# A change to a kernel

A Trainium2 kernel in raw Bass. Each change is traced through the code before it is run; then its result is given, and at the end why.

## The inputs

From the reference program:

~~~python
D_MODEL = 1024
BATCH = 1
SEQ = 512
DEPTH = 1
DSA_PATTERNS = ((128, 1), (512, 4), (2048, 16))
DSA_GROUPS = 3
DSA_HEADS = 8
DSA_HEAD_DIM = 64
DSA_WIDTH = DSA_HEADS * DSA_HEAD_DIM
DSA_BLOCK = 128
ROPE_THETA = 10000.0
GDN_HEADS = 8
GDN_KEY_DIM = 64
GDN_VAL_DIM = 64
GDN_K_WIDTH = GDN_HEADS * GDN_KEY_DIM
GDN_V_WIDTH = GDN_HEADS * GDN_VAL_DIM
GDN_CONV = 4
GDN_CHUNK = 64
NORM_EPS = 1e-6
IN_SIZES = (
    DSA_GROUPS * 3 * DSA_WIDTH,
    DSA_WIDTH,
    2 * GDN_K_WIDTH + GDN_V_WIDTH,
    GDN_V_WIDTH,
    GDN_HEADS,
    GDN_HEADS,
    D_MODEL,
    D_MODEL,
)
IN_WIDTH = sum(IN_SIZES)
GRID_W = 64
CTX_LEN = 256
HEAD_DIM = D_MODEL // 16
A_HEADS = 4
B_HEADS = 4
C_HEADS = 8
A_WIDTH = A_HEADS * HEAD_DIM
B_WIDTH = B_HEADS * HEAD_DIM
C_WIDTH = C_HEADS * HEAD_DIM
MIX_WIDTH = A_WIDTH + B_WIDTH + C_WIDTH
HGRN_CHUNK = 16
HGRN_F_FLOOR = 1e-20
RWKV_W_RANK = 64
RWKV_A_RANK = 64
RWKV_G_RANK = 128
RWKV_LN_EPS = 64e-5
NA_WIN_ROWS = 8
NA_WIN_COLS = 16
def setup_inputs(seed=0):
    out = dict(first_inputs(seed))
    for name, value in second_inputs(seed + 1).items():
        if name != "x":
            out[name + "_2"] = value
    return out
def setup_inputs(seed=0):
    import zlib
    import numpy as np
    out = dict(_drawn_inputs(seed))
    spreads = {}
    factors = {'gdn_norm_w': 3.034,
     'ctx_2': 13.748,
     'norm1_gain_2': 8.0,
     'norm2_gain_2': 37.808,
     'b_ada_2': 2.973,
     'hgrn_gn_gain_2': 64.0,
     'rwkv_w_up_2': 30.384,
     'rwkv_a0_2': 8.0,
     'rwkv_kk_scale_2': 200.0,
     'rwkv_k_a_2': 8.0,
     'rwkv_ln_gain_2': 200.0,
     'rwkv_ln_bias_2': 200.0,
     'na_q_gain_2': 64.0,
     'na_k_gain_2': 64.0,
     'na_rpb_2': 200.0,
     'b_router_group_2': 64.0,
     'b_router_expert_2': 64.0,
     'c_ctx_2': 6.438,
     'rwkv_w0_2': 8.0}
    for name, (base, spread) in spreads.items():
        noise = np.random.default_rng([zlib.crc32(name.encode()), seed]).standard_normal(out[name].shape)
        drawn = base * np.exp(spread * noise) if base else spread * noise
        out[name] = jnp.asarray(drawn.astype(out[name].dtype))
    for name, factor in factors.items():
        out[name] = (out[name] * factor).astype(out[name].dtype)
    return out
~~~

## The kernel

This version passes the check below. Parts that the changes do not touch are left out, as marked.

~~~python
import math
from contextlib import ExitStack
import numpy as np
import concourse.bass as bass
from concourse import mybir
F32 = mybir.dt.float32
ALU = mybir.AluOpType
ACT = mybir.ActivationFunctionType
AX = mybir.AxisListType
P = 128
S = 512
CTX = 256
T2 = CTX + S
D = 1024
KD = D // P
TT = S // P
TC = T2 // P
CT = CTX // P
HD = 64
# ... lines 20 to 31 left out
        self.segs, self.values = segs, values
class Chain:
    def __init__(self, eng, sem):
        self.eng, self.sem, self.n = eng, sem, 0
# ... lines 36 to 41 left out
    turn = 0
# ... lines 43 to 54 left out
        s.sem = dict(zip(names, self.handles))
# ... lines 56 to 64 left out
class Program:
    def __init__(self, sems, **engines):
        self.sems, self.engines = list(sems), engines
def in_turn(*parts, over=None, start=0.0):
    total = over or start + sum(share for share, prog in parts)
    spans, at = [], start
    for share, prog in parts:
        spans.append((at / total, share / total, prog))
        at += share
    computing = [[e for e in prog.engines if e != "sync"] for lo, share, prog in spans]
    sems = [f"{i}_{n}" for i, (lo, share, prog) in enumerate(spans) for n in prog.sems]
    sems += ["ended"] if len(spans) > 1 else []
    def run(engine):
        def body(eng, sem):
            for i, (lo, share, prog) in enumerate(spans):
                if engine not in prog.engines:
                    continue
                yield lo
                if i:
                    eng.wait_ge(sem["ended"], sum(len(c) for c in computing[:i]))
                for at in prog.engines[engine](eng, {n: sem[f"{i}_{n}"] for n in prog.sems}):
                    yield lo + at * share
                if i < len(spans) - 1 and engine in computing[i]:
                    eng.drain().then_inc(sem["ended"], 1)
        return body
    return Program(sems, **{e: run(e) for e in sorted({e for lo, share, prog in spans for e in prog.engines})})
def follow(*parts):
    total = sum(share for share, prog in parts)
    spans, at = [], 0.0
# ... lines 94 to 108 left out
        self.ring, self.tiles, self.at = ring, tiles, 0
        self.landed = [nc.alloc_semaphore(f"landed{i}") for i in range(self.N)]
        self.used = nc.alloc_semaphore("used")
# ... lines 112 to 114 left out
    def weights(self, g, k):
        return self.ring[:, g % self.N, k * P:(k + 1) * P]
# ... lines 117 to 126 left out
        at, i, g = min(waiting)
        waiting.remove((at, i, g))
        after = next(g, None)
        if after is not None:
            waiting.append((max(at, after), i, g))
LOG_EXP, LOG, SIGMOID, SILU = "natural_log_exp_and_others", "natural_log", "sigmoid_and_others", "silu_and_others"
def weave(nc, name, *programs, table=None):
    with Stage(nc, name, *[f"{i}_{n}" for i, prog in enumerate(programs) for n in prog.sems]) as st:
        sems = [{n: st.sem[f"{i}_{n}"] for n in prog.sems} for i, prog in enumerate(programs)]
        def begin(engine, eng):
            woven([prog.engines[engine](eng, sem) for prog, sem in zip(programs, sems) if engine in prog.engines])
        @st.block.sync
        def _(sync):
            begin("sync", sync)
        @st.block.tensor
        def _(pe):
            begin("tensor", pe)
        @st.block.vector
        def _(dve):
            begin("vector", dve)
        @st.block.scalar
        def _(act):
            if table is not None:
                act.preload_act_table_set(table)
            begin("scalar", act)
        @st.block.gpsimd
        def _(pool):
            begin("gpsimd", pool)
# ... lines 155 to 157 left out
def projection(nc, K, h, tiles, banks, emptied=None):
    n, first, ws = len(tiles), K.stream.take(len(tiles)), K.stream
    def place(t, out):
        bank, at, width = out[0], out[1], out[2]
        return K.psum[:, banks[2 * (t % 2) + bank], at:at + width]
    def tensor(eng, sem):
        left = sem["emptied"] if emptied is None else emptied
# ... lines 165 to 180 left out
        left = sem["emptied"] if emptied is None else emptied
# ... lines 182 to 189 left out
    return Program(["emptied"] if emptied is None else [], sync=ws.requests(first, n), tensor=tensor, scalar=scalar)
# ... lines 191 to 226 left out
                eng.wait_ge(sem["used"], k - 1)
            nc.scalar.activation(K.tmp[:, k % 2], x[:, k], ACT.Square).then_inc(sem["squared"], 1)
        yield 0.45
        eng.wait_ge(sem["used"], KD)
# ... lines 231 to 240 left out
            nc.tensor.matmul(K.psum[:, 0], K.ones, K.tmp[:, k % 2], start=(k == 0), stop=(k == KD - 1)).then_inc(sem["used"], 1)
# ... lines 242 to 251 left out
    rstd = K.rstd[:, slot, :n_tok]
    nc.scalar.activation(rstd, K.psum[:, bank, :n_tok], ACT.Ln, scale=1.0 / D, bias=K.eps).then_inc(sem["rooted"], 1)
    eng.wait_ge(sem["rooted"], done + 1)
    nc.scalar.activation(rstd, rstd, ACT.Exp, scale=-0.5).then_inc(sem["rooted"], 1)
# ... lines 256 to 265 left out
                eng.wait_ge(sem["used"], k - 1)
            nc.scalar.activation(square[:, k % 2], ctx[:, k], ACT.Square).then_inc(sem["squared"], 1)
        yield 0.6
        eng.wait_ge(sem["used"], KD)
# ... lines 270 to 274 left out
            nc.tensor.matmul(K.psum[:, bank, :CTX], K.ones, square[:, k % 2], start=(k == 0), stop=(k == KD - 1)).then_inc(sem["used"], 1)
# ... lines 276 to 292 left out
                eng.wait_ge(sem["used"], k - 1)
            nc.scalar.activation(K.tmp[:, k % 2], x[:, k], ACT.Square).then_inc(sem["squared"], 1)
        eng.wait_ge(sem["used"], KD)
# ... lines 296 to 303 left out
            nc.tensor.matmul(K.psum[:, banks[1]], K.ones, K.tmp[:, k % 2], start=(k == 0), stop=(k == KD - 1)).then_inc(sem["used"], 1)
# ... lines 305 to 317 left out
    bank = lambda k: 2 + k % NB
# ... lines 319 to 373 left out
def roped(nc, K, h, out, cos, sin, banks):
    n, quarter, ws = 24, HD // 2, K.stream
    first = ws.take(n)
# ... lines 377 to 381 left out
        for at in requests(eng, sem):
# ... lines 383 to 388 left out
                eng.wait_ge(sem["emptied"], t - 3)
# ... lines 390 to 392 left out
    def vector(eng, sem):
        for t in range(n):
# ... lines 395 to 400 left out
            ps = K.psum[:, banks[t % 4]]
# ... lines 402 to 404 left out
            nc.vector.tensor_tensor(out[:, t], ps, cos[0], ALU.mult).then_inc(sem["emptied"], 1)
            eng.wait_ge(sem["emptied"], t + 1)
# ... lines 407 to 410 left out
def values(nc, K, h, v, z, banks):
    ws, parts, groups = K.stream, KD // 2, 3
    n, nz = parts * groups, 4
    first = ws.take(n + nz)
    def tensor(eng, sem):
# ... lines 416 to 422 left out
                    eng.wait_ge(sem["emptied"], TT * (g - 1) + u + 1)
# ... lines 424 to 430 left out
        for t in range(nz):
# ... lines 432 to 434 left out
            eng.wait_ge(sem["emptied"], TT * (groups - 1) + t + 1)
# ... lines 436 to 438 left out
    def scalar(eng, sem):
        for g in range(groups):
            yield (parts * (g + 1) - 0.4) / (n + nz)
            for u in range(TT):
# ... lines 443 to 446 left out
                nc.scalar.activation(v[:, g, u], K.psum[:, banks[u]], ACT.Copy).then_inc(sem["emptied"], 1)
        for t in range(nz):
            yield (n + t + 1.1) / (n + nz)
# ... lines 450 to 456 stand in the diff
            yield t / nt
            if t >= nb:
                eng.wait_ge(sem["read"], t - nb + 1)
            nc.tensor.matmul(K.psum[:, banks[t % nb], :n], K.rot, x, start=True, stop=True).then_inc(sem["rotated"], 1)
    def vector(eng, sem):
        for t, x in enumerate(tiles):
            yield (t + 0.5) / nt
            eng.wait_ge(sem["rotated"], t + 1)
            nc.vector.tensor_tensor(K.tmp[:, t % 2, :n], K.psum[:, banks[t % nb], :n], sin, ALU.mult).then_inc(sem["read"], 1)
# ... lines 466 to 476 stand in the diff
    chunks_of = []
    for p, pair in enumerate(pairs):
        n_keys = len(pair[0].values)
        chunks_of.append([(par, j, min(4, n_keys - j), j // 4 % 2) for par in range(2) for j in range(0, n_keys, 4)])
    flat = [ch for group in chunks_of for ch in group]
    first = [sum(len(g) for g in chunks_of[:p]) for p in range(n_pairs + 1)]
    def by(who, n):
        return sum(ch[3] == who for ch in flat[:n])
    steps = n_pairs + 2
    def tensor(eng, sem):
        def score(p, g):
# ... lines 488 to 490 left out
            for par in range(2):
                q, k, n, col, mask = pairs[p][par].segs[g]
                m = nc.tensor.matmul(K.psum[:, sbanks[2 * (u % 2) + par], :n], q, k, start=True, stop=True)
            m.then_inc(sem["scored"], 1)
# ... lines 495 to 505 stand in the diff
            n_keys = len(pairs[p][0].values)
            eng.wait_ge(sem["copied_act"], by(0, first[p + 1]))
            eng.wait_ge(sem["copied_dve"], by(1, first[p + 1]))
            eng.wait_ge(sem["inverse"], p + 1)
            if p >= 1:
                eng.wait_ge(sem["taken"], p)
# ... lines 512 to 518 left out
            m.then_inc(sem["mixed"], 1)
        for p in range(steps):
            yield p / steps
            if p < n_pairs:
                for g in range(nseg - 1):
                    score(p, g)
            if p >= 2:
                yield (p + 0.25) / steps
                mix(p - 2)
# ... lines 528 to 536 stand in the diff
            if p >= 2:
                eng.wait_ge(sem["turned"], first[p - 1])
# ... lines 539 to 544 stand in the diff
                    m = nc.vector.tensor_tensor_reduce(s_sb[:, p % 2, par, col:col + n], K.psum[:, sbanks[2 * (u % 2) + par], :n], bias,
                                                       HD ** -0.5, -3e38, ALU.add, ALU.max, top[:, p % 2, par, g:g + 1])
                m.then_inc(sem["masked"], 1)
            if p >= 2:
                eng.wait_ge(sem["exped"], 2 * p - 2)
            eng.wait_ge(sem["masked"], (p + 1) * nseg)
            nc.vector.tensor_reduce(low[:, p % 2], top[:, p % 2], AX.X, ALU.max, negate=True).then_inc(sem["maxed"], 1)
        def invert(p):
            eng.wait_ge(sem["exped"], 2 * p + 2)
            if p >= 2:
                eng.wait_ge(sem["mixed"], p - 1)
            nc.vector.reciprocal(inv[:, p % 2], den[:, p % 2]).then_inc(sem["inverse"], 1)
        def take_pair(p):
            eng.wait_ge(sem["mixed"], p + 1)
            take(p, K.psum[:, mbank, :P], K.psum[:, mbank, P:2 * P], link).then_inc(sem["taken"], 1)
# ... lines 560 to 590 stand in the diff
                    eng.wait_ge(sem["inverse"], p - 1)
                n_all = len(pairs[p][0].values) * P
                for par in range(2):
                    nc.scalar.activation(s_sb[:, p % 2, par, :n_all], s_sb[:, p % 2, par, :n_all], ACT.Exp,
                                         bias=low[:, p % 2, par:par + 1], accum_out=den[:, p % 2, par:par + 1]).then_inc(sem["exped"], 1)
    return Program(["scored", "masked", "maxed", "exped", "inverse", "turned", "copied_act", "copied_dve", "mixed", "taken", "v"],
                   tensor=tensor, vector=vector, scalar=scalar)
def dilated_attention(nc, K, sb, qk, v, window, causal, far, stat, gated):
    s_sb, pt_sb = sb("s_sb", [P, 3, 2, 2 * P]), sb("pt_sb", [P, 2, 4, P])
# ... lines 600 to 606 left out
    with Stage(nc, "dsa", "scored", "masked", "lowered", "exped", "turned", "copied_act", "copied_dve", "mixed", "taken") as st:
        sem = st.sem
        def copied(eng, u):
            eng.wait_ge(sem[("copied_act", "copied_dve")[u % 2]], u // 2 + 1)
        @st.block.tensor
        def _(pe):
# ... lines 613 to 625 left out
            def turn(u):
                pe.wait_ge(sem["exped"], 2 * u + 2)
                if u >= 2:
                    copied(pe, u - 2)
                for par in range(2):
                    for j in range(keys(u)):
                        at = (2 * par + j) * P
                        ins = nc.tensor.transpose(K.psum[:, 4 + u % 2, at:at + P], s_sb[:, u % 3, par, j * P:(j + 1) * P], K.ident[:])
                ins.then_inc(sem["turned"], 1)
# ... lines 635 to 638 left out
                    pe.wait_ge(sem["taken"], u - 1)
# ... lines 640 to 645 left out
                ins.then_inc(sem["mixed"], 1)
# ... lines 647 to 654 left out
        def _(dve):
            def mask(u):
                m, which, t = units[u]
                n = keys(u) * P
                bias = (window[:, 2 * P - n:], causal[:, :n])[which]
                dve.wait_ge(sem["scored"], u + 1)
                if u >= 3:
                    dve.wait_ge(sem["turned"], u - 2)
                if u >= 2:
                    dve.wait_ge(sem["lowered"], u - 1)
                for par in range(2):
                    ins = nc.vector.tensor_tensor_reduce(s_sb[:, u % 3, par, :n], K.psum[:, 2 * (u % 2) + par, :n], bias, HD ** -0.5,
                                                         -3e38, ALU.add, ALU.max, top[:, u % 2, par:par + 1])
                ins.then_inc(sem["masked"], 1)
                dve.wait_ge(sem["masked"], u + 1)
                nc.vector.tensor_scalar(low[:, which, t, 2 * m:2 * m + 2], top[:, u % 2], -1.0, None, ALU.mult).then_inc(sem["lowered"], 1)
# ... lines 671 to 676 left out
                        dve.wait_ge(sem["mixed"], u - 3)
                    nc.vector.tensor_copy(pt_sb[:, (u - 2) % 2].rearrange("p j n -> p (j n)"), K.psum[:, 4 + (u - 2) % 2]).then_inc(sem["copied_dve"], 1)
                if u >= 3:
                    m, which, t = units[u - 3]
                    dve.wait_ge(sem["mixed"], u - 2)
                    to = gated[:, m, t * P:(t + 1) * P] if which == 0 else far[:, m, t]
                    nc.vector.tensor_copy(to, K.psum[:, 6 + (u - 3) % 2, :P]).then_inc(sem["taken"], 1)
# ... lines 684 to 698 left out
                        act.wait_ge(sem["mixed"], u - 3)
# ... lines 700 to 703 left out
                    ins.then_inc(sem["copied_act"], 1)
# ... lines 705 to 762 left out
def first_block(nc, K, a, x1):
    top = ExitStack()
    def sb(name, shape, stack=top):
        return stack.enter_context(nc.sbuf_tensor(name, shape, F32))
    h = sb("h1", [P, KD, S])
    K.gdn_gain = sb("gdn_gain", [P, S])
    held = ExitStack()
    def hold(name, shape):
        return held.enter_context(nc.sbuf_tensor(name, shape, F32, side="right"))
    z, order, masks = hold("z_dsa", [P, 4, S]), hold("order", [P, TT, P]), hold("masks", [P, 2, 2 * P])
    window, causal = masks[:, 0], masks[:, 1]
# ... lines 774 to 777 left out
    far, stat, far_stat = hold("o_far", [P, 4, TT, P]), hold("d_stat", [P, 2, 2, TT, 8]), hold("d_far", [P, 2, TT, 8])
# ... lines 779 to 792 left out
        h2 = K.h2
# ... lines 794 to 799 left out
    def sb(name, shape):
        return nc.alloc_sbuf_tensor(name, shape, F32, side="right")
    K.vecs2, K.rows2, K.reset = sb("vecs2", [P, N_VECS2]), sb("rows2", [P, 768]), sb("reset", [P, T2])
    at = 0
# ... lines 804 to 807 left out
    K.cond, K.b_ada, K.norm1, K.norm2 = take(16), take(48), take(8), take(8)
    K.hlb, K.mu, K.rw, K.na_gain, K.desc, K.eps_ln = take(8), take(9), take(18), take(2), take(8), take(1)
    K.count, K.one_row = take(SLOTS), take(N_EXP)
    K.mod, K.gains = sb("mod", [P, 48, 2]), sb("gains", [P, 3, KD])
def second_inputs(nc, K):
    K.far, K.inputs = ExitStack(), ExitStack()
    K.nqkv = [K.far.enter_context(nc.sbuf_tensor(n, shape, F32, side="right"))
              for n, shape in (("n_q", [P, 4, S]), ("n_k", [P, 4, T2]), ("n_v", [P, NCH, 512]))]
    K.h2 = K.inputs.enter_context(nc.sbuf_tensor("h2", [P, KD, T2], F32, side="right"))
ADA_GROUPS, ADA_PARTS, ADA_SLOTS = 3, 4, 4
def merge_first(nc, K, h, gated, merged, gates, other, banks):
    n, ws = 2 * KD, K.stream
    first = ws.take(n)
    def tensor(eng, sem):
        at = 0.0
# ... lines 823 to 853 left out
    def sb(name, shape):
        return ph.enter_context(nc.sbuf_tensor(name, shape, F32))
    ring = sb("ada_ring", [P, ADA_SLOTS, KD // ADA_PARTS, 4, 512])
    wide, out = sb("ada_cond", [P, KD, 32]), sb("ada_out", [P, 2, 512])
    n_parts, banks = ADA_GROUPS * ADA_PARTS, 6
    after = {}
# ... lines 860 to 863 left out
    n, ws = 2 * KD, K.stream
    first = ws.take(n)
    with Stage(nc, "merge", "gated", "taken", "v", *[f"ada{j}" for j in range(ADA_SLOTS)],
               "vecs", "zero", "silud", "used", "copied", "turned", "modded") as st:
        sem = st.sem
# ... lines 869 to 872 left out
                    sync.wait_ge(sem["used"], part - ADA_SLOTS + 1)
# ... lines 874 to 903 left out
                m.then_inc(sem["used"], 1)
            def turn(g):
                pe.wait_ge(sem["copied"], g + 1)
                if g >= 1:
                    pe.wait_ge(sem["modded"], g)
                for q in range(4):
                    m = nc.tensor.transpose(K.psum[:, banks + 1, q * P:(q + 1) * P], out[:, g % 2, q * P:(q + 1) * P], K.ident[:])
                m.then_inc(sem["turned"], 1)
# ... lines 912 to 914 left out
                    pe.wait_ge(sem["taken"], (i - banks) // 2 + 1)
# ... lines 916 to 932 left out
                    act.wait_ge(sem["taken"], x - 1)
# ... lines 934 to 938 left out
                            act.wait_ge(sem["used"], part + 1)
# ... lines 940 to 956 left out
                nc.vector.tensor_tensor(merged[:, x], merged[:, x], K.rstd[:, 0], ALU.add).then_inc(sem["taken"], 1)
                dve.wait_ge(sem["taken"], x + 1)
# ... lines 959 to 968 left out
    ws = K.stream
    first = ws.take(KD)
# ... lines 971 to 978 left out
                eng.wait_ge(sem["taken"], t - 3)
# ... lines 980 to 993 left out
            nc.vector.tensor_tensor(x[:, t], K.psum[:, banks[t % 4]], x[:, t], ALU.add).then_inc(sem["taken"], 1)
# ... lines 995 to 997 left out
            eng.wait_ge(sem["taken"], t + 1)
# ... lines 999 to 1001 left out
    return Program(["taken", "squared", "summed"], sync=ws.requests(first, KD), tensor=tensor, vector=vector, scalar=scalar)
# ... lines 1003 to 1009 left out
                eng.wait_ge(sem["done"], i - 1)
# ... lines 1011 to 1020 left out
                        eng.wait_ge(sem["taken"], i - 1)
                m = nc.tensor.matmul(K.psum[:, banks[i % 2]], ring[:, i % 2, k], src[k], start=(k == 0), stop=(k == 5))
            m.then_inc(sem["done"], 1)
# ... lines 1024 to 1026 left out
            eng.wait_ge(sem["done"], i + 1)
            nc.vector.scalar_tensor_tensor(x[:, t], K.psum[:, banks[i % 2]], gain[:, t:t + 1], x[:, t], ALU.mult, ALU.add).then_inc(sem["taken"], 1)
# ... lines 1029 to 1212 left out
def rms(nc, K, tiles, n, gains, mean, banks):
# ... lines 1214 to 1216 left out
    def scalar(eng, sem):
        for group in groups:
            for t in group:
# ... lines 1220 to 1222 left out
                nc.scalar.activation(K.tmp[:, t % 2, :n(t)], tiles[t], ACT.Square).then_inc(sem["squared"], 1)
# ... lines 1224 to 1230 left out
    def tensor(eng, sem):
        for t in range(nt):
# ... lines 1233 to 1236 left out
            nc.tensor.matmul(root(t), K.head_ones, K.tmp[:, t % 2, :n(t)], start=True, stop=True).then_inc(sem["summed"], 1)
    def vector(eng, sem):
        for t, x in enumerate(tiles):
            yield min(1.0, (t - t % 4 + 3.5) / nt)
# ... lines 1241 to 1252 stand in the diff
            yield (t + 0.6) / nt
            eng.wait_ge(sem["floored"], t + 1)
            nc.scalar.activation(r, r, ACT.Ln).then_inc(sem["rooted"], 1)
            eng.wait_ge(sem["rooted"], 2 * t + 1)
            nc.scalar.activation(r, r, ACT.Exp, scale=-0.5).then_inc(sem["rooted"], 1)
    def tensor(eng, sem):
        for t, x in enumerate(tiles):
# ... lines 1260 to 1263 left out
            nc.tensor.matmul(K.psum[:, banks[t % nb], :n(t)], K.head_ones, K.tmp[:, t % 2, :n(t)], start=True, stop=True).then_inc(sem["summed"], 1)
# ... lines 1265 to 1344 left out
def gdn_products(nc, K, g, Gt, qkv, kb_e, at, attn, dec, dec2, banks):
# ... lines 1346 to 1348 left out
    def tensor(eng, sem):
        for b, (c, half) in enumerate(batches):
# ... lines 1351 to 1358 left out
            for which in range(2):
# ... lines 1360 to 1363 left out
                for i in range(4):
                    hh = 2 * i + half
                    m, r = hh // 2, (hh % 2) * HD
                    kk = qkv[r:r + HD, 4 + m, c * P:(c + 1) * P]
# ... lines 1368 to 1484 left out
    def sb(name, shape, stack=ph):
        return stack.enter_context(nc.sbuf_tensor(name, shape, F32))
# ... lines 1487 to 1652 left out
def turns(nc, K, jobs, emit, banks, taken=None):
    groups = [jobs[i:i + 4] for i in range(0, len(jobs), 4)]
    n, nb = len(groups), len(banks)
    def tensor(eng, sem):
        left = sem["taken"] if taken is None else taken
        for g, group in enumerate(groups):
            yield g / n
            if g >= nb:
                eng.wait_ge(left, g - nb + 1)
            for j, x in enumerate(group):
                m = nc.tensor.transpose(K.psum[:, banks[g % nb], j * P:(j + 1) * P], x, K.ident)
            m.then_inc(sem["turned"], 1)
    def vector(eng, sem):
        left = sem["taken"] if taken is None else taken
        for g, group in enumerate(groups):
            yield (g + 0.7) / n
            eng.wait_ge(sem["turned"], g + 1)
            emit(g, K.psum[:, banks[g % nb], :len(group) * P]).then_inc(left, 1)
    return Program(["turned", "taken"] if taken is None else ["turned"], tensor=tensor, vector=vector)
def hgrn_levels(nc, K, q, k, c, acc, e, f, banks):
    parts = [x[:].rearrange("p n t -> p (n t)")[:, i * 2 * S:(i + 1) * 2 * S].rearrange("p (n t) -> p n t", n=2)
             for x in (e, f) for i in range(3)]
    Q, KK = parts[0:3], parts[3:6]
# ... lines 1676 to 1835 left out
def hgrn(nc, K, h2, mix, others):
    ph = ExitStack()
    def sb(name, shape, stack=ph):
        return stack.enter_context(nc.sbuf_tensor(name, shape, F32))
# ... lines 1840 to 1842 left out
    e_tot, stat = sb("h_etot", [P, 4, NCH]), sb("h_stat", [P, 16])
# ... lines 1844 to 1864 left out
def neighbourhood_tables(nc, K, loads, table, window, none):
    def sync(eng, sem):
        yield 0.0
        for to, of in loads:
            eng.dma_start(to, of).then_inc(sem["loaded"], 16)
    def vector(eng, sem):
        yield 0.0
        nc.vector.memset(none[:], 0.0)
        yield 0.5
        eng.wait_ge(sem["loaded"], 16 * len(loads))
        for hh in range(8):
            yield 0.5 + 0.06 * hh
            tb = table[:, hh].rearrange("p (j n) -> p j n", n=HD)
            nc.vector.scalar_tensor_tensor(tb, tb, HD ** 0.5, over_rows(window[:], 14), ALU.mult, ALU.add)
    return Program(["loaded"], sync=sync, vector=vector)
def neighbourhood(nc, K, q, k, v, mix, table, none, s_sb, pt_sb, stat):
    items = []
    for m in range(4):
        for t, hh in [(t, hh) for t in range(TT) for hh in (2 * m, 2 * m + 1)]:
            r = (hh % 2) * HD
            qq = q[r:r + HD, m, t * P:(t + 1) * P]
            off = (6 - 2 * t) * HD
            segs = [(qq, k[r:r + HD, m, CTX:], S, 0, table[:, hh, off:off + S]), (qq, k[r:r + HD, m, 0:CTX], CTX, S, none[:])]
            vals = [v[:, j, hh * HD:(hh + 1) * HD] for j in list(range(CT, NCH)) + list(range(CT))]
            items.append(Item(segs, vals))
    def take(p, ps, inverse, link):
# ... lines 1891 to 1897 stand in the diff
    segs = [(0, CTX, 1), (CTX, S, CTX + 2)]
    def gpsimd(eng, sem):
        yield 0.0
        nc.gpsimd.memset(px[:], 0.0).then_inc(sem["zeroed"], 1)
    def tensor(eng, sem):
# ... lines 1903 to 1931 stand in the diff
            for at, n, col in segs:
                m = nc.vector.scalar_tensor_tensor(p_mix[:, t, at:at + n], p_mix[:, t, at:at + n], 0.5, px[:, t % 2, col:col + n], ALU.mult, ALU.subtract)
            link(m)
# ... lines 1935 to 1941 stand in the diff
        yield 0.0
        eng.preload_act_table_set(SIGMOID)
        nc.scalar.activation(p_mix[:, 6], p_mix[:, 6], ACT.Tanh)
        nc.scalar.activation(p_mix[:, 8], p_mix[:, 8], ACT.Sigmoid)
        eng.preload_act_table_set(LOG_EXP)
    def vector(eng, sem):
        yield 0.0
        for m in range(2):
            nc.vector.tensor_scalar(kk[:, m], p_mix[:, 2 + m], K.rw[:, 4 + m:5 + m], None, ALU.mult)
    return Program([], scalar=scalar, vector=vector)
def rwkv_gates(nc, K, p_mix, up_w, g_T, bank):
    def tensor(eng, sem):
        for t in range(TT):
            yield t / TT
            if t >= 1:
                eng.wait_ge(sem["copied"], t)
            nc.tensor.matmul(K.psum[:, bank, 0:256], p_mix[:, 8, CTX + t * P:CTX + (t + 1) * P], up_w[:, 2], start=True, stop=True).then_inc(sem["done"], 1)
    def scalar(eng, sem):
        for t in range(TT):
            yield (t + 0.5) / TT
# ... lines 1962 to 1975 stand in the diff
    bonus, y = sb("r_bonus", [P, 2, S]), sb("r_y", [P, TT, 256])
    r_, k_ = p_mix[:, 0:2], p_mix[:, 2:4]
    for d in range(2):
        rwkv_direction(nc, K, d, up_w, r_, k_, p_mix, kk, v_T, bonus, y, filler(d))
    mean, sq, extra = sb("r_mean", [P, 32]), sb("r_sq", [P, TT, 256]), sb("r_extra", [P, TT, 256])
    return rwkv_end(nc, K, r_, bonus, y, mean, sq, extra, v_T[:, CT:CT + TT], g_T, mix, 6, (5, 7))
def rwkv_end(nc, K, r_, bonus, y, mean, sq, extra, v, g, mix, bank, banks):
    gain, bias = K.rows2[:, 256:512], K.rows2[:, 512:768]
    b_mean, stat = mean[:, 0:16], mean[:, 16:32]
    heads = lambda x: x.rearrange("p t (h d) -> p (t h) d", d=HD)
    side = lambda x, m: x[:, :, m * P:(m + 1) * P]
    def vector(eng, sem):
        link = Chain(eng, sem["v"])
        yield 0.0
        for m in range(2):
            nc.vector.scalar_tensor_tensor(bonus[:, m], r_[:, m, CTX:], K.rw[:, 8 + m:9 + m], bonus[:, m], ALU.mult, ALU.mult).then_inc(sem["scaled"], 1)
# ... lines 1992 to 2043 left out
def rwkv_direction(nc, K, d, up_w, r_, k_, p_mix, kk, v_T, bonus, y, filler):
    ph = ExitStack()
    def sb(name, shape, stack=ph):
        return stack.enter_context(nc.sbuf_tensor(f"r{d}_{name}", shape, F32))
# ... lines 2048 to 2266 left out
def rwkv_scan(nc, K, d, moves, states, re, y):
    order = ORDER[d]
    outs = [(i, j - CT) for i, j in enumerate(order) if j >= CT]
    with Stage(nc, f"rs{d}", "stepped", "state", "out", "taken") as st:
# ... lines 2271 to 2291 left out
        def _(dve):
            def take(n):
# ... lines 2294 to 2307 left out
def rwkv_scores(nc, K, d, r_, kk, kd, ak, both, bias, at, bt, cd, spare, small, banks):
# ... lines 2309 to 2314 left out
    early, late = (0, half) if d == 0 else (half, 0)
# ... lines 2316 to 2319 left out
    def views(j):
        return slice(j * P, (j + 1) * P), slice(j * P + late, j * P + late + half), slice(j * P + early, j * P + early + half)
    def score(u, qt, rows, cols):
        b = banks[2 * (u % slots)]
        return K.psum[rows, b:b + 2].rearrange("p r (m q t) -> p r m q t", m=2, q=2)[:, :, :, qt, cols]
# ... lines 2325 to 2330 stand in the diff
        for j in range(NCH):
            t, ts, es = views(j)
            x = j % 2
# ... lines 2334 to 2355 left out
    def vector(eng, sem):
        def take(u):
            j, kt = units[u]
            eng.wait_ge(sem["scored"], u + 1)
            for qt in range(2 if j >= CT else 1):
                mask = (K.before, K.upto)[qt] if d == 0 else (K.after, K.from_)[qt]
# ... lines 2362 to 2538 left out
def experts(nc, K, a, x1, mod, gains, out, result):
    RANKS = 7
    ph = ExitStack()
    def sb(name, shape, stack=ph, dt=F32):
        return stack.enter_context(nc.sbuf_tensor(name, shape, dt))
# ... lines 2544 to 2721 left out
            def turn(i):
                pe.wait_ge(sem["made"], 2 * i + 2)
                if i >= 1:
                    pe.wait_ge(sem["tcopied"], i)
                lots_turn(nc, K, W).then_inc(sem["turned"], 1)
# ... lines 2727 to 2788 left out
def further_stage(nc, K, a, h_tok, rank, lots, lots_i, n_lots, result, W, weights, count1):
    wg, wu, wd = weights.tile(0, KD), weights.tile(1, KD), weights.tile(2, KD)
    with Stage(nc, "more", "loaded", "selected", "gathered", "xcopied", "upped", "gated", "hidden", "turned", "tcopied",
               "downed", "rcopied", "stored", "over", "v") as st:
        sem = st.sem
        def turns(eng, body):
            n = eng.value_load(n_lots[0:1, 0:1], min_val=0, max_val=N_EXTRA)
            with eng.If(n > 0):
                with eng.Fori(0, n) as x:
                    body(x)
# ... lines 2799 to 2853 left out
def second_block(nc, K, a, x1, out):
    ph = ExitStack()
    def sb(name, shape, stack=ph):
        return stack.enter_context(nc.sbuf_tensor(name, shape, F32))
    mod, gains = K.mod, K.gains
    with ExitStack() as p1:
        mix_h = sb("mix_h", [P, 2, S], p1)
# ... lines 2861 to 2892 stand in the diff
        pr.close()
    experts(nc, K, a, x1, mod, gains, out, result)
    ph.close()
N_VECS2 = 16 + 48 + 8 + 8 + 8 + 9 + 18 + 2 + 8 + 1 + SLOTS + N_EXP
def build(nc, a, out):
# ... lines 2898 to 2900 left out
    def sb(name, shape):
        return top.enter_context(nc.sbuf_tensor(name, shape, F32))
# ... lines 2903 to 2914 left out
    x1 = sb("x1", [P, KD, S])
    second_buffers(nc, K)
    K.ring_stack = ExitStack()
    K.exp_landed, K.exp_used = [nc.alloc_semaphore(f"expert{i}") for i in range(ExpertWeights.N)], nc.alloc_semaphore("expert_used")
    ring = K.ring_stack.enter_context(nc.sbuf_tensor("wring", [P, Stream.N, KD * P], F32, side="right"))
    flat = lambda x: x.rearrange("p k n -> p (k n)")
    w1, w2 = ([flat(a[x][i]) for i in range(a[x].shape[0])] for x in ("w1f", "w2f"))
    values, outs = ([flat(a[x][i]) for i in range(a[x].shape[0])] for x in ("w1v", "wo1"))
# ... lines 2923 to 2929 stand in the diff
def feature_tiles(w):
    k, n = w.shape
# ... lines 2932 to 2939 left out
def constants():
# ... lines 2941 to 2951 left out
    levelc = np.stack([np.concatenate([m[:HD, :HD], m[HD:, HD:]], 0) for m in inner], 1)
# ... lines 2953 to 2964 left out
def second_arrays(c, ctx, c_ctx, norm1_gain, norm2_gain, w_ada, b_ada, w_in, w_out, hgrn_lb_logits, hgrn_gn_gain,
# ... lines 2966 to 2980 left out
    na = [columns(np.tile(na_q_gain[0], 2)), columns(np.tile(na_k_gain[0], 2))]
# ... lines 2982 to 2992 left out
    out["na_window"] = np.tile(np.where((ck >= ws) & (ck < ws + 16), 0.0, NEG).astype(f32), (2, 1))
# ... lines 2994 to 3031 left out
~~~

## The check

Each version is built for the chip and then run in the instruction-level simulator with its race detector on. The run must end, and the outputs must be finite and agree with the reference within bounds. A version can fail by a data race, a semaphore race, a deadlock, NaN or inf, wrong values, a read of memory that it has not written, or a refusal by the build. The simulator fills memory that was never written with NaN and refuses most reads of bytes that still belong to an earlier tile.

## Change 1, to the kernel above

~~~diff
--- before.py
+++ after.py
@@ -450,7 +450,7 @@
             eng.wait_ge(ws.used, first + n + t + 1)
             nc.scalar.activation(z[:, t], K.psum[:, banks[t]], ACT.Silu)
     return Program(["summed", "emptied"], sync=ws.requests(first, n + nz), tensor=tensor, scalar=scalar)
-def rope(nc, K, tiles, n, cos, sin, banks):
+def rope(nc, K, tiles, n, cos, sin, banks, done):
     nb, nt = len(banks), len(tiles)
     def tensor(eng, sem):
         for t, x in enumerate(tiles):
@@ -466,11 +466,11 @@
             nc.vector.tensor_tensor(x, x, cos, ALU.mult).then_inc(sem["scaled"], 1)
             eng.wait_ge(sem["read"], t + 1)
             eng.wait_ge(sem["scaled"], t + 1)
-            nc.vector.tensor_tensor(x, x, K.tmp[:, t % 2, :n], ALU.add)
+            nc.vector.tensor_tensor(x, x, K.tmp[:, t % 2, :n], ALU.add).then_inc(done, 1)
     return Program(["rotated", "read", "scaled"], tensor=tensor, vector=vector)
 def attention(nc, K, items, s_sb, pt_sb, stat, take, sbanks, tbanks, mbank):
     pairs = [(items[i], items[i + 1]) for i in range(0, len(items), 2)]
-    n_pairs, nseg = len(pairs), len(items[0].segs)
+    n_pairs, nseg, nt = len(pairs), len(items[0].segs), len(tbanks)
     top = stat[:, 0:4 * nseg].rearrange("p (s h g) -> p s h g", s=2, h=2)
     at = 4 * nseg
     low, den, inv = (stat[:, at + 4 * i:at + 4 * i + 4].rearrange("p (s h) -> p s h", h=2) for i in range(3))
@@ -495,11 +495,12 @@
         def turn(p):
             for c, (par, j0, n, who) in enumerate(chunks_of[p], first[p]):
                 eng.wait_ge(sem["exped"], 2 * p + par + 1)
-                if c >= 2:
-                    old = flat[c - 2][3]
-                    eng.wait_ge(sem[("copied_act", "copied_dve")[old]], by(old, c - 1))
+                if c >= nt:
+                    old = flat[c - nt][3]
+                    eng.wait_ge(sem[("copied_act", "copied_dve")[old]], by(old, c - nt + 1))
+                yield (p + 1.72 + 0.05 * (c - first[p])) / steps
                 for j in range(n):
-                    m = nc.tensor.transpose(K.psum[:, tbanks[c % 2], j * P:(j + 1) * P],
+                    m = nc.tensor.transpose(K.psum[:, tbanks[c % nt], j * P:(j + 1) * P],
                                             s_sb[:, p % 2, par, (j0 + j) * P:(j0 + j + 1) * P], K.ident[:])
                 m.then_inc(sem["turned"], 1)
         def mix(p):
@@ -528,9 +529,8 @@
             yield (p + 0.5) / steps
             if p < n_pairs:
                 score(p, nseg - 1)
-            yield (p + 0.75) / steps
             if 1 <= p <= n_pairs:
-                turn(p - 1)
+                yield from turn(p - 1)
     def vector(eng, sem):
         link = Chain(eng, sem["v"])
         def mask(p):
@@ -539,6 +539,8 @@
                 eng.wait_ge(sem["maxed"], p - 1)
             for g in range(nseg):
                 u = p * nseg + g
+                if g == nseg - 1:
+                    yield (p + 0.6) / steps
                 eng.wait_ge(sem["scored"], u + 1)
                 for par in range(2):
                     q, k, n, col, bias = pairs[p][par].segs[g]
@@ -560,31 +562,31 @@
         for p in range(steps):
             yield (p + 0.2) / steps
             if p < n_pairs:
-                mask(p)
-            yield (p + 0.5) / steps
+                yield from mask(p)
+            yield (p + 0.65) / steps
             if 1 <= p <= n_pairs:
                 invert(p - 1)
             if p >= 2:
                 take_pair(p - 2)
-            yield (p + 0.9) / steps
             if 1 <= p <= n_pairs:
                 for c, (par, j0, n, who) in enumerate(chunks_of[p - 1], first[p - 1]):
                     if who == 1:
+                        yield (p + 0.75 + 0.05 * (c - first[p - 1])) / steps
                         eng.wait_ge(sem["turned"], c + 1)
                         if p >= 2:
                             eng.wait_ge(sem["mixed"], p - 1)
-                        nc.vector.tensor_copy(pt_sb[:, par, j0 * P:(j0 + n) * P], K.psum[:, tbanks[c % 2], :n * P]).then_inc(sem["copied_dve"], 1)
+                        nc.vector.tensor_copy(pt_sb[:, par, j0 * P:(j0 + n) * P], K.psum[:, tbanks[c % nt], :n * P]).then_inc(sem["copied_dve"], 1)
     def scalar(eng, sem):
         for p in range(n_pairs + 1):
-            yield (p + 0.7) / steps
             if p >= 1:
                 for c, (par, j0, n, who) in enumerate(chunks_of[p - 1], first[p - 1]):
                     if who == 0:
+                        yield (p + 0.75 + 0.05 * (c - first[p - 1])) / steps
                         eng.wait_ge(sem["turned"], c + 1)
                         if p >= 2:
                             eng.wait_ge(sem["mixed"], p - 1)
-                        nc.scalar.activation(pt_sb[:, par, j0 * P:(j0 + n) * P], K.psum[:, tbanks[c % 2], :n * P], ACT.Copy).then_inc(sem["copied_act"], 1)
-            yield (p + 0.9) / steps
+                        nc.scalar.activation(pt_sb[:, par, j0 * P:(j0 + n) * P], K.psum[:, tbanks[c % nt], :n * P], ACT.Copy).then_inc(sem["copied_act"], 1)
+            yield (p + 0.93) / steps
             if p < n_pairs:
                 eng.wait_ge(sem["maxed"], p + 1)
                 if p >= 2:
@@ -1241,12 +1243,14 @@
             eng.wait_ge(sem["rooted"], t + 1)
             nc.vector.scalar_tensor_tensor(x, root(t), gains[t], x, ALU.mult, ALU.mult).then_inc(sem["scaled"], 1)
     return Program(["squared", "summed", "logged", "rooted", "scaled"], scalar=scalar, tensor=tensor, vector=vector)
-def l2(nc, K, tiles, n, gains, floor, banks):
+def l2(nc, K, tiles, n, gains, floor, banks, ready):
     nb, nt = len(banks), len(tiles)
     def scalar(eng, sem):
         for t, x in enumerate(tiles):
             r = K.rstd[:, t % 2, :n(t)]
             yield t / nt
+            if t == 0:
+                eng.wait_ge(*ready)
             if t >= 2:
                 eng.wait_ge(sem["summed"], t - 1)
             nc.scalar.activation(K.tmp[:, t % 2, :n(t)], x, ACT.Square).then_inc(sem["squared"], 1)
@@ -1891,7 +1895,7 @@
         to = mix[:, p // TT, p % TT * P:(p % TT + 1) * P]
         link(nc.vector.tensor_copy(to, ps))
         return nc.vector.tensor_tensor(to, to, inverse, ALU.mult)
-    return attention(nc, K, items, s_sb, pt_sb, stat, take, range(4), range(4, 6), 6)
+    return attention(nc, K, items, s_sb, pt_sb, stat, take, range(4), (4,), 5)
 def rwkv_projections(nc, K, h2, p_mix, px, banks):
     nt, ws = 9, K.stream
     first = ws.take(nt)
@@ -1903,29 +1907,30 @@
         for t in range(nt):
             yield t / nt
             eng.wait_ge(ws.landed[(first + t) % ws.N], 16 * ((first + t) // ws.N + 1))
-            if t >= 2:
-                eng.wait_ge(sem["emptied"], t - 1)
             for g, (at, n, col) in enumerate(segs):
                 for k in range(KD):
-                    if k % 2 == 0:
+                    if k % 2 == 0 or g == 1:
                         yield (t + (at + n * k / KD) / T2) / nt
-                    m = nc.tensor.matmul(K.psum[:, banks[(t % 2) * 2 + g], :n], ws.weights(first + t, k), h2[:, k, at:at + n], start=(k == 0), stop=(k == KD - 1))
-            m.then_inc(ws.used, 1)
+                    if k == 0 and t >= 1:
+                        eng.wait_ge(sem["emptied"], 2 * t - 1 + g)
+                    m = nc.tensor.matmul(K.psum[:, banks[g], :n], ws.weights(first + t, k), h2[:, k, at:at + n], start=(k == 0), stop=(k == KD - 1))
+                m.then_inc((sem["begun"], ws.used)[g], 1)
     def scalar(eng, sem):
         eng.wait_ge(sem["zeroed"], 1)
         for t in range(nt):
-            yield (t + 1.1) / nt
-            eng.wait_ge(ws.used, first + t + 1)
+            yield (t + 0.4) / nt
             if t >= 2:
                 eng.wait_ge(sem["shifted"], t - 1)
             for g, (at, n, col) in enumerate(segs):
-                m = nc.scalar.activation(px[:, t % 2, col:col + n], K.psum[:, banks[(t % 2) * 2 + g], :n], ACT.Copy)
-            m.then_inc(sem["emptied"], 1)
+                if g == 1:
+                    yield min(1.0, (t + 1.03) / nt)
+                eng.wait_ge(*((sem["begun"], t + 1), (ws.used, first + t + 1))[g])
+                nc.scalar.activation(px[:, t % 2, col:col + n], K.psum[:, banks[g], :n], ACT.Copy).then_inc(sem["emptied"], 1)
     def vector(eng, sem):
         link = Chain(eng, sem["v"])
         for t in range(nt):
-            yield (t + 1.25) / nt
-            eng.wait_ge(sem["emptied"], t + 1)
+            yield min(1.0, (t + 1.15) / nt)
+            eng.wait_ge(sem["emptied"], 2 * t + 2)
             for at, n, col in segs:
                 m = nc.vector.tensor_tensor(p_mix[:, t, at:at + n], px[:, t % 2, col - 1:col - 1 + n], px[:, t % 2, col + 1:col + 1 + n], ALU.add)
             link(m)
@@ -1935,7 +1940,7 @@
             for at, n, col in segs:
                 m = nc.vector.scalar_tensor_tensor(p_mix[:, t, at:at + n], p_mix[:, t, at:at + n], K.mu[:, t:t + 1], px[:, t % 2, col:col + n], ALU.mult, ALU.add)
             m.then_inc(sem["shifted"], 1)
-    return Program(["zeroed", "emptied", "shifted", "v"],
+    return Program(["zeroed", "begun", "emptied", "shifted", "v"],
                    gpsimd=gpsimd, sync=ws.requests(first, nt), tensor=tensor, scalar=scalar, vector=vector)
 def rwkv_scales(nc, K, p_mix, kk):
     def scalar(eng, sem):
@@ -1962,14 +1967,9 @@
             eng.wait_ge(sem["done"], t + 1)
             nc.scalar.activation(g_T[:, t], K.psum[:, bank, 0:256], ACT.Copy).then_inc(sem["copied"], 1)
     return Program(["done", "copied"], tensor=tensor, scalar=scalar)
-def rwkv_early(nc, K, p_mix, kk, v_T, g_T, up_w, bank):
-    tiles = [kk[:, m, at:at + n] for m in range(2) for at, n in ((0, S), (S, CTX))]
+def rwkv_values(nc, K, p_mix, v_T, bank):
     vjobs = [p_mix[:, 4 + m, j * P:(j + 1) * P] for j in range(NCH) for m in range(2)]
-    return in_turn(
-        (4, rwkv_scales(nc, K, p_mix, kk)),
-        (26, l2(nc, K, tiles, lambda t: (S, CTX)[t % 2], [1.0] * 4, 1e-24, [bank])),
-        (8, turns(nc, K, vjobs, lambda g, ps: nc.vector.tensor_copy(v_T[:, 2 * g:2 * g + 2], ps.rearrange("p (j n) -> p j n", j=2)), [bank])),
-        (8, rwkv_gates(nc, K, p_mix, up_w, g_T, bank)), over=50)
+    return turns(nc, K, vjobs, lambda g, ps: nc.vector.tensor_copy(v_T[:, 2 * g:2 * g + 2], ps.rearrange("p (j n) -> p j n", j=2)), [bank], taken=K.v_turned)
 def rwkv(nc, K, ph, p_mix, kk, v_T, g_T, up_w, mix, filler):
     def sb(name, shape, stack=ph):
         return stack.enter_context(nc.sbuf_tensor(name, shape, F32))
@@ -2325,6 +2325,7 @@
     def pairs(x):
         return x.rearrange("p (r m) t -> p r m t", m=2)
     def scalar(eng, sem):
+        eng.wait_ge(K.v_turned, 3)
         def corner(j):
             eng.wait_ge(sem["taken"], 2 * j + 1)
             nc.scalar.activation(pairs(at[eh, j, :, 1]), score(2 * j, 0, eh, lh), ACT.Copy).then_inc(sem["corner"], 1)
@@ -2861,32 +2862,36 @@
         far, inputs, pr, pn = K.far, K.inputs, ExitStack(), ExitStack()
         h2, (q, k, v) = K.h2, K.nqkv
         hgrn(nc, K, h2, mix_h, neighbourhood_tiles(q, k, v))
-        mix_r, mix_n = sb("mix_r", [P, 2, S], p1), sb("mix_n", [P, 4, S], p1)
-        p_mix, kk = sb("p_mix", [P, 9, T2], pr), sb("r_kk", [P, 2, T2], pr)
-        v_T, g_T, up_w = sb("r_vT", [P, NCH, 256], pr), sb("r_gT", [P, TT, 256], pr), sb("r_up", [P, 3, 256], pr)
+        mix_n = sb("mix_n", [P, 4, S], p1)
+        p_mix, px = sb("p_mix", [P, 9, T2], pr), sb("px", [P, 2, T2 + 3], pr)
+        g_T, up_w = sb("r_gT", [P, TT, 256], pr), sb("r_up", [P, 3, 256], pr)
+        kk = px[:, :, 0:T2]
         table, window, none = sb("n_table", [P, 8, 14 * HD], pn), sb("n_window", [P, HD], pn), sb("n_none", [P, CTX], pn)
-        with ExitStack() as p4:
-            px = sb("px", [P, 2, T2 + 3], p4)
-            cos, sin = K.rstd[:, 0], K.rstd[:, 1]
-            loads = [(window[:], a["na_window"]), (table[:], a["na_table"]), (cos, a["cos2"]), (sin, a["sin2"]),
-                     (up_w[:], a["rw_up"]), (K.halves, a["levelc"])]
-            tiles = [q[:, m] for m in range(4)] + [k[:, m, CTX:] for m in range(4)] + [k[:, m, 0:CTX] for m in range(4)]
-            weave(nc, "rp", rwkv_projections(nc, K, h2, p_mix, px, range(4)), in_turn(
-                (26, neighbourhood_tables(nc, K, loads, table, window, none)),
-                (40, rms(nc, K, tiles, lambda t: S if t < 8 else CTX, [K.na_gain[:, 0:1]] * 4 + [K.na_gain[:, 1:2]] * 8, 1.0 / HD, range(4, 8))),
-                (24, rope(nc, K, tiles[:8], S, cos, sin, range(4, 8))), over=100), table=LOG_EXP)
+        s_sb, pt_sb, stat = sb("n_s", [P, 2, 2, 6 * P], pn), sb("n_pt", [P, 2, 6 * P], pn), sb("n_stat", [P, 20], pn)
+        cos, sin = K.rstd[:, 0], K.rstd[:, 1]
+        loads = [(window[:], a["na_window"]), (table[:], a["na_table"]), (cos, a["cos2"]), (sin, a["sin2"]),
+                 (up_w[:], a["rw_up"]), (K.halves, a["levelc"])]
+        tiles = [q[:, m] for m in range(4)] + [k[:, m, CTX:] for m in range(4)] + [k[:, m, 0:CTX] for m in range(4)]
+        kk_tiles = [kk[:, m, at:at + n] for m in range(2) for at, n in ((0, S), (S, CTX))]
+        weave(nc, "rn", in_turn(
+            (26, neighbourhood_tables(nc, K, loads, table, window, none)),
+            (26, rms(nc, K, tiles, lambda t: S if t < 8 else CTX, [K.na_gain[:, 0:1]] * 4 + [K.na_gain[:, 1:2]] * 8, 1.0 / HD, range(4))),
+            (20, rope(nc, K, tiles[:8], S, cos, sin, range(4), K.rotated)),
+            (110, neighbourhood(nc, K, q, k, v, mix_n, table, none, s_sb, pt_sb, stat))),
+            in_turn((130, rwkv_projections(nc, K, h2, p_mix, px, (6, 7))),
+                    (4, rwkv_scales(nc, K, p_mix, kk)),
+                    (26, l2(nc, K, kk_tiles, lambda t: (S, CTX)[t % 2], [1.0] * 4, 1e-24, [6], (K.rotated, 8))),
+                    (8, rwkv_gates(nc, K, p_mix, up_w, g_T, 7)), over=182), table=LOG_EXP)
         inputs.close()
-        with ExitStack() as p4:
-            s_sb, pt_sb, stat = sb("n_s", [P, 2, 2, 6 * P], p4), sb("n_pt", [P, 2, 6 * P], p4), sb("n_stat", [P, 20], p4)
-            weave(nc, "na", neighbourhood(nc, K, q, k, v, mix_n, table, none, s_sb, pt_sb, stat),
-                  rwkv_early(nc, K, p_mix, kk, v_T, g_T, up_w, 7))
         pn.close()
         far.close()
         K.ring_stack.close()
+        mix_r, v_T = sb("mix_r", [P, 2, S], pr), sb("r_vT", [P, NCH, 256], pr)
         ring = sb("wo_ring", [P, 2, 6, P], pr)
         gain = mod[:, 16:24, 0]
+        early = lambda d: early_project(nc, K, a, ring, mix_h, mix_n, x1, gain, range(4 * d, 4 * d + 4), (6, 7))
         end = rwkv(nc, K, pr, p_mix, kk, v_T, g_T, up_w, mix_r,
-                   lambda d: early_project(nc, K, a, ring, mix_h, mix_n, x1, gain, range(4 * d, 4 * d + 4), (6, 7)))
+                   lambda d: early(d) if d else in_turn((8, rwkv_values(nc, K, p_mix, v_T, 7)), (60, early(d))))
         wide = sb("wo2", [P, KD, 2, P], pr)
         zeros, result = sb("m_zeros", [P, D], pr), nc.dram_tensor("expert_rows", (LOTS * SLOTS, D), F32).ap()
         weave(nc, "po2", last_project(nc, K, a, wide, mix_r, x1, gain, K.mixed), end, clear_lots(nc, K, zeros, result), table=LOG_EXP)
@@ -2923,7 +2928,8 @@
     merges = [[flat(a[x][i // 2]) if i % 2 else w1[at + i // 2] for i in range(2 * KD)] for x, at in (("upa", 44), ("upb", 52))]
     K.stream = Stream(nc, ring, w1[:24] + values + w1[24:28] + w1[28:40] + w1[40:44] + merges[0] + merges[1] + outs
                       + w2[2:6] + w2[0:2] + w2[23:27] + w2[15:23] + w2[27:31] + w2[6:15])
-    K.h_emptied, K.z_emptied, K.z_gated, K.mixed, K.x_again = (nc.alloc_semaphore(n) for n in ("h_emptied", "z_emptied", "z_gated", "mixed", "x_again"))
+    K.h_emptied, K.z_emptied, K.z_gated, K.mixed, K.x_again, K.rotated, K.v_turned = (
+        nc.alloc_semaphore(n) for n in ("h_emptied", "z_emptied", "z_gated", "mixed", "x_again", "rotated", "v_turned"))
     first_block(nc, K, a, x1)
     second_block(nc, K, a, x1, out)
     top.close()
~~~

### Trace

1. Hunks in order.
 - `rope` gains `done`, incremented by the last add of each tile.
 - `attention`: `nt = len(tbanks)` replaces 2; `turn` and `mask` become generators; yields move.
 - `l2` gains `ready`, a wait at t == 0.
 - `neighbourhood`: score banks 0-3, turn bank 4, mix bank 5.
 - `rwkv_projections`: one bank per segment, new `begun`, two `emptied` increments per tile.
 - `rwkv_early` becomes `rwkv_values`, using `K.v_turned`.
 - `rwkv_scores` scalar waits `K.v_turned` 3.
 - `second_block`: stages "rp" and "na" merge into "rn"; `kk` aliases `px`; `mix_r` and `v_T` are allocated later.
 - Two semaphores are allocated.

2. Does one turn bank hold? Each pair has 6 keys, giving chunks (0,0,4,ACT), (0,4,2,DVE), (1,0,4,ACT), (1,4,2,DVE). With nt = 1, c = 1 waits `copied_act` >= by(0,1) = 1. c = 2 waits `copied_dve` >= by(1,2) = 1. c = 4 waits `copied_dve` >= by(1,4) = 2. The last, c = 63, waits `copied_act` >= by(0,63) = 32. Each is exactly the copy of chunk c-1, so bank 4 is empty before reuse. Four transposes fill 4*128 fp32 = 2048 bytes, one bank.

3. Are the generators all driven? `yield from turn(p - 1)` and `yield from mask(p)` cover both; `score`, `mix`, `invert` stay plain. No call is lost.

4. Attention order per step p, as printed. PE: score at p and p+0.5, mix(p-2) at p+0.25, turns at p+0.72 to p+0.87. DVE: mask at p+0.2 and p+0.6, `maxed` after that, invert and take at p+0.65, copies at p+0.80 and p+0.90. ACT: copies at p+0.75 and p+0.85, exps at p+0.93. mix(p-2) needs copies and inverse of step p-1, both earlier. mask(p) needs `turned` first[p-1], from step p-1. For p = 0 those waits are skipped; the tail p = 17 only mixes and takes. `pt_sb` copies still wait `mixed` p-1.

5. One kind of inversion exists: in `turn` the copied waits stand before the yield, so PE gets, for instance, the wait for chunk 0's copy at p+0.72 while ACT gets that copy at p+0.75. Can another program's ACT item in those 0.03 steps need a PE item after 0.72? A step is 110/182/18 = 0.0336; a projection tile is 130/182/9 = 0.0794, or 2.36 steps. PE to ACT gaps are 0.15 tile (0.35 step) for g = 0 and about 0.11 tile (0.27 step) for g = 1. The gates' gap is half of 0.011, 0.16 step. None fits inside 0.03 step, so no cycle forms there. Some `l2` yields are left out; its tile is 1.06 steps and the two printed ACT yields are 0.6 tile apart.

6. Projection counts. PE at tile t, segment g waits `emptied` 2t-1+g: t = 1 waits 1 then 2; t = 4 waits 7 then 8; t = 8 waits 15 then 16. ACT increments once per segment, so value 2t-1 is segment 0 of tile t-1 and 2t is segment 1. ACT reads bank 6 after `begun` t+1, bank 7 after `ws.used`. DVE waits 2t+2: both segments in `px`. Reuse of `px[:, t % 2]` still waits `shifted` t-1. Segment 1's matmuls come after segment 0's, and the Trainium skill's tensor engine page has matmuls complete in program order, so one `ws.used` still releases the weights.

7. Banks across programs in "rn": rms, rope and scores 0-3 in turn, turning 4, mixing 5, projections 6 and 7, l2 6, gates 7. The last two follow projections through `ended`. Program one and program two are disjoint, so no two-engine collision arises between them.

8. `K.rstd` and `K.tmp` are shared now. cos and sin lie in both `rstd` slots, and rope uses `tmp`. l2 starts in the other program: what keeps its Square off rope's `tmp`? `K.rotated` >= 8, with tiles[:8] giving exactly eight increments, each on the add that is the final `tmp` read and follows `scaled`, hence the cos read. Rms's PE reads of `tmp` precede rope's vector through `ended` >= 4. ACT's wait is at 134/182 = 0.736, rope is emitted by 72/182 = 0.396, so it cannot block its own producer.

9. `up_w` is loaded by a DMA in program one and read by gates in program two. DVE waits `loaded` in the tables part, then reaches `rotated`, ACT waits that, and gates wait l2's drains. The chain is closed.

10. `kk = px[:, :, 0:T2]`: the first write is `rwkv_scales`, behind `ended` >= 4 (PE, ACT, DVE, Pool drains), after every `px` read. Each row is 771 long, 768 used. Scales has no yield inside its table swap, so no Exp of attention falls between SIGMOID and LOG_EXP. Uses in later left-out lines cannot be checked for flattening.

11. Space in "rn": old left tensors in "rp" sum to 4096+8192+27648+6144+6144+4096+3072+28672+256+1024+6168 = 95512 bytes. New: 8192+27648+6168+4096+3072+28672+256+1024+12288+6144+80 = 97640. Growth is 2128 bytes, with h2 and the ring live; ring depth and constants are left out, so the total cannot be formed.

12. `rwkv_values`: 12 jobs, 3 groups; `v_turned` ends at 3, PE waits 1 and 2. Early projection on banks 6 and 7 waits two drains, and its sync waits them too. `v_T` is written here before scoring's ACT passes 3. Could that ACT wait stall DVE before its 3rd copy? DVE emits it at 2.7/3*8/68 = 0.106 of the filler. If filler and scores share a weave, an earlier DVE or PE item needing ACT work behind that wait would close a cycle; the printed `corner` needs `taken` from DVE, not the reverse. The rest is left out.

13. `l2` and `rope` now need an extra argument; the printed callers pass it. Any caller in left-out lines is unknown.

14. Nothing printed leads to failure. The riskiest new access is l2's write of `K.tmp` and `K.rstd` beside rope, closed by `eng.wait_ge(*ready)` with (K.rotated, 8). Remaining doubt lies in space and in the `v_turned` wait's position; a pass is forecast.

Verdict before the run: it passes the check (chance of passing: 75 in 100).

### Result

The version passed the check. It also gave the right result on a Trainium2 chip.

## Why change 1 passed

A near version deadlocked:

~~~text
DeadlockException: Deadlock detected!
simulate(): machine quiescent with 25 timeline(s) still parked — deadlock:
  Core 0: PE waits for DVE, DVE waits for PE.
  The program has branches, so an instruction said to be still to come may never run.
  Core 0: PE is stuck at I-8178 (Matmult, kernel.py:1963): rn_1_ended (Sem217) is 8 and must be >= 9. DVE I-8823 (Drain, just before kernel.py:558) would add 1, but comes 7 instructions after I-8816, where DVE is stuck.
  Core 0: DVE is stuck at I-8816 (CustomDveAnt, ker
~~~

From that version to this one (the hunks that bear on the fault; 3 others are left out):

~~~diff
--- before.py
+++ after.py
@@ -542,4 +540,6 @@
             for g in range(nseg):
                 u = p * nseg + g
+                if g == nseg - 1:
+                    yield (p + 0.6) / steps
                 eng.wait_ge(sem["scored"], u + 1)
                 for par in range(2):
@@ -563,14 +563,14 @@
             yield (p + 0.2) / steps
             if p < n_pairs:
-                mask(p)
-            yield (p + 0.5) / steps
+                yield from mask(p)
+            yield (p + 0.65) / steps
             if 1 <= p <= n_pairs:
                 invert(p - 1)
             if p >= 2:
                 take_pair(p - 2)
-            yield (p + 0.9) / steps
             if 1 <= p <= n_pairs:
                 for c, (par, j0, n, who) in enumerate(chunks_of[p - 1], first[p - 1]):
                     if who == 1:
+                        yield (p + 0.75 + 0.05 * (c - first[p - 1])) / steps
                         eng.wait_ge(sem["turned"], c + 1)
                         if p >= 2:
~~~

The easiest place to break was the order in which `woven` issues the two programs on PE and DVE. In units of attention steps, the gates start at (160 - 72) / 110 * 18 = 14.4. There PE issues a wait for `ended` >= 4 + 2 + 3 = 9, which includes the DVE drain after `l2`.

The near version issued all of `mask(p)` at p + 0.2, although PE issues `score(p, nseg - 1)` only at p + 0.5. In step 14, DVE would wait at 14.2 for a score that PE issues at 14.5, behind the gates. The gates wait for a drain that stands behind the mask on DVE.

The message shows this: PE is stuck with `rn_1_ended` at 8 of 9. The missing drain comes seven instructions after the stuck DVE instruction I-8816, which is likely the mask's `tensor_tensor_reduce`; the line naming its wait is cut off.

In this version `if g == nseg - 1:` with `yield (p + 0.6) / steps`, driven by `yield from mask(p)`, lets the drain go first. The earlier kernel also masked at p + 0.2, but its `over=50` handovers into the value turns and gates fell at 10.8 and 13.68, outside the 0.2 to 0.5 gap, and the one into `l2`, at 1.44, waited for drains issued at 0, ahead of the mask. The rule comes from the code's queue order and the message.

The trace in hindsight. The forecast was right, but the deciding line was not credited. Step 4 listed "mask at p+0.2 and p+0.6" and "score at p and p+0.5" without asking what the split prevents. Step 5 tested only ACT gaps near the turns, leaving out DVE and the `ended` handover at 14.4.

Step 14 is false in "The riskiest new access is l2's write": the near run broke at the mask and the gates' `ended` wait, kept apart by the yield at p + 0.6. Its "Remaining doubt lies in space and in the `v_turned` wait's position" misses the same place.

The other numbers recount correctly, including 97640 bytes and growth of 2128. Steps 5, 10, 11, 12 and 13 had parts resting on left-out lines; the result settles the doubts about space, the `v_turned` wait and other callers.

To carry over. When programs are woven onto shared in-order engine queues, convert every yield and every `ended` handover to one scale. Check that no consumer's wait is issued before its producer with a cross-engine handover wait falling between them whose awaited drain stands behind the consumer's wait.
